# A change to a kernel

A Trainium2 kernel in Tile. Each change is traced through the code before it is run; then its result is given, and at the end why.

## The inputs

From the reference program:

~~~python
D_MODEL = 1024
BATCH = 1
SEQ = 1024
DEPTH = 2
DEC_BATCH = 1
DEC_SEQ = 1024
PAST_LEN = 128
N_EVEN = (DEPTH + 1) // 2
N_ODD = DEPTH // 2
EPS = 1e-5
D_SSD = D_MODEL
SSD_HEAD_DIM = 64
SSD_HEADS = D_SSD // SSD_HEAD_DIM
SSD_GROUPS = 2
SSD_STATE = 64
SSD_CHUNK = 128
D_CONV = 5
CONV_CH = D_SSD + 2 * SSD_GROUPS * SSD_STATE
D_ATT = D_MODEL
DA_HEAD_DIM = 64
DA_HEADS = D_ATT // (2 * DA_HEAD_DIM)
Q_BLOCK = 128
N_BUCKETS = 32
MAX_DISTANCE = 128
IN_AB = D_SSD + CONV_CH + 2 * SSD_HEADS + 4 * D_ATT
D_AB = D_SSD + D_ATT
D_S5 = D_MODEL
S5_GROUP = 16
S5_GROUPS = D_S5 // S5_GROUP
S5_STATE = 64
IN_C = 2 * D_S5
kernel_name = 'hybrid_ssd_diffattn_s5_encoder'
_first_inputs = setup_inputs
_narrow_inputs = setup_inputs
~~~

The reference program's inputs, by name, type and shape:

~~~text
x_prompt: float32 [1, 1024, 1024]
x_sample: float32 [1, 1024, 1024]
norm_w: float32 [2, 1024]
final_norm_w: float32 [1024]
rel_bias: float32 [32, 8]
w_in_ab: float32 [1, 1024, 6432]
conv_w: float32 [1, 5, 1280]
conv_b: float32 [1, 1280]
ssd_dt_bias: float32 [1, 2, 16]
ssd_A_log: float32 [1, 2, 16]
ssd_D: float32 [1, 16]
ssd_norm_w: float32 [1, 1024]
diff_lambda: float32 [1, 4, 64]
diff_subln_w: float32 [1, 128]
w_out_ab: float32 [1, 2048, 1024]
w_in_c: float32 [1, 1024, 2048]
s5_lambda_re: float32 [1, 2, 64, 64]
s5_lambda_im: float32 [1, 2, 64, 64]
s5_log_dt: float32 [1, 2, 64]
s5_B_re: float32 [1, 64, 64, 16]
s5_B_im: float32 [1, 64, 64, 16]
s5_C_re: float32 [1, 2, 64, 16, 64]
s5_C_im: float32 [1, 2, 64, 16, 64]
s5_D: float32 [1, 1024]
w_glu: float32 [1, 1024, 1024]
b_glu: float32 [1, 1024]
w_out_c: float32 [1, 1024, 1024]
~~~

## The kernel

This version passes the check below. Parts that the changes do not touch are left out, as marked.

~~~python
import math
from contextlib import ExitStack, contextmanager
import numpy as np
import concourse.bass as bass
import concourse.bacc as bacc
import concourse.tile as tile
from concourse import mybir
from concourse.bass_utils import run_bass_kernel_spmd
from concourse.masks import make_identity
F32 = mybir.dt.float32
F32R = mybir.dt.float32r
BF16 = mybir.dt.bfloat16
I32 = mybir.dt.int32
AF = mybir.ActivationFunctionType
AL = mybir.AluOpType
AX = mybir.AxisListType
PSUM = bass.MemoryType.PSUM
DRAM = bass.MemoryType.DRAM
S = 1024
D = 1024
NT = 8
H_SSD = 16
H_ATT = 8
EPS = 1e-5
VPRIO = 1000000
EVD, EVS, EVG = 5, 6, 8
SLATE = 400
EB, ACOMB = 4, 2
HFAST = True
WB, WR, AR = 18, 3, 2
ALOD = (1, 3)
TOPL = 2048
LOD = ()
LOD = ()
GACT = 8
TENG = (0, 0)
MENG = (0, 1)
SENG = (0, 0, 0, 1, 0, 0)
MB, TB, BB, HB, XB, INK = 2, 3, 3, 3, 3, 1
Z0, X0, DT0, Q0, K0, V0, G0 = 0, 1024, 2304, 2336, 3360, 4384, 5408
BUCKET_EDGES = (8, 12, 16, 23, 32, 46, 64, 91)
def bucket_onehot():
    rel = np.arange(-1023, 1024)
    n = np.abs(rel)
    b = np.where(n < 8, n, 7 + sum((n >= e).astype(np.int64) for e in BUCKET_EDGES))
    b = b + np.where(rel > 0, 16, 0)
    oh = np.zeros((32, TOPL), np.float32)
    oh[b, np.arange(2047)] = 1.0
    return oh
class Kern:
    def __init__(self, ctx, tc, ins, outs):
        self.ctx, self.tc, self.nc = ctx, tc, tc.nc
        self.i = ins
        self.outs = outs
        self.n = 0
        self.queue = []
        self.dram = ctx.enter_context(tc.tile_pool(name="dram", bufs=1, space=DRAM))
        self.const = ctx.enter_context(tc.tile_pool(name="const", bufs=1))
        self.wp = ctx.enter_context(tc.tile_pool(name="wp", bufs=1))
        self.ap_ = ctx.enter_context(tc.tile_pool(name="actp", bufs=1))
        self.io = ctx.enter_context(tc.tile_pool(name="io", bufs=1))
        self.ps = ctx.enter_context(tc.tile_pool(name="ps", bufs=1, space=PSUM))
    def nm(self, p):
        self.n += 1
        return f"{p}_{self.n}"
    def dt_(self, shape, name, dt=F32):
        return self.dram.tile(shape, dt, tag=name, name=name)
    def ct(self, shape, name, dt=F32):
        return self.const.tile(shape, dt, tag=name, name=name)
    def psq(self):
        return self.ps.tile([128, 512], F32, tag="q", name=self.nm("q"), bufs=3)
    def psv(self):
        return self.ps.tile([128, 512], F32, tag="pv", name=self.nm("pv"), bufs=1)
    def pst(self):
        return self.ps.tile([128, 512], F32, tag="tr", name=self.nm("tr"), bufs=2)
    def psd(self):
        t = self.cur["ps"]
        return self.ps.tile([128, 512], F32, tag=t, name=self.nm(t), bufs=2)
    def hot(self):
        return self.tc.high_priority(offset=0)
    @contextmanager
    def stream(self, vec, pool=None, bufs=0):
        old = getattr(self, "cur", None)
        self.cur = dict(ps="tr" if vec else "dn", px="v" if vec else "p", ev=(pool, bufs))
        if vec:
            with self.tc.high_priority(offset=VPRIO):
                yield
        else:
            yield
        self.cur = old
    def dma(self, out, in_):
        self.nc.sync.dma_start(out=out, in_=in_)
    def mm(self, out, l, r, start, stop):
        self.nc.tensor.matmul(out, lhsT=l, rhs=r, start=start, stop=stop)
    def tt(self, out, a, b, op, eng=None):
        (eng or self.nc.vector).tensor_tensor(out=out, in0=a, in1=b, op=op)
    def stt(self, out, a, sc, b, op0, op1):
        self.nc.vector.scalar_tensor_tensor(out=out, in0=a, scalar=sc, in1=b, op0=op0, op1=op1)
    def ts(self, out, a, s1, op0, s2=None, op1=None):
        if op1 is None:
            self.nc.vector.tensor_scalar(out=out, in0=a, scalar1=s1, scalar2=None, op0=op0)
        else:
            self.nc.vector.tensor_scalar(out=out, in0=a, scalar1=s1, scalar2=s2, op0=op0, op1=op1)
    def act(self, out, in_, func=AF.Copy, **kw):
        self.nc.scalar.activation(out=out, in_=in_, func=func, **kw)
    def tp(self, out, in_, n=128):
        self.nc.tensor.transpose(out, in_, self.ident[:n, :n])
    C4 = dict(ab=2, E=3, G=2, x=2, y=4)
    def c4(self, sp, tag, shape=(128, 1024)):
        n = int(np.prod(shape[1:]))
        t = sp.tile([128, 1028 if tag == "ab" else 1024], F32, tag=tag, name=self.nm(tag), bufs=self.C4[tag])
        t = t[:shape[0], :n]
        if len(shape) == 3:
            t = t.rearrange("p (a b) -> p a b", b=shape[2])
        return t
    def rsqrt(self, pool, src, n, mul, add, extra=None, tag="rs", fast=False):
        nc = self.nc
        tag = self.cur["px"] + tag
        x = pool.tile([128, n], F32, tag=tag + "x", name=self.nm("rsx"), bufs=2)
        i_ = pool.tile([128, n], I32, tag=tag + "i", name=self.nm("rsi"), bufs=2)
        y = pool.tile([128, n], F32, tag=tag + "y", name=self.nm("rsy"), bufs=2)
        u = pool.tile([128, n], F32, tag=tag + "u", name=self.nm("rsu"), bufs=2)
        if extra is None:
            self.ts(x, src, mul, AL.mult, add, AL.add)
        else:
            self.stt(x, src, mul, extra, AL.mult, AL.add)
        self.ts(i_, x.bitcast(I32), 1, AL.logical_shift_right)
        self.ts(y.bitcast(I32), i_, -1, AL.mult, 0x5F3759DF, AL.add)
        if not fast:
            g = nc.gpsimd
            for _ in range(3):
                self.tt(u, y, y, AL.mult, g)
                self.tt(u, u, x, AL.mult, g)
                g.tensor_scalar(out=u, in0=u, scalar1=-0.5, scalar2=1.5, op0=AL.mult, op1=AL.add)
                self.tt(y, y, u, AL.mult, g)
            return y
        self.ts(x, x, -0.5, AL.mult)
        for _ in range(3):
            if n == 1:
                self.stt(u, y, x, y, AL.mult, AL.mult)
            else:
                self.tt(u, y, y, AL.mult)
                self.tt(u, u, x, AL.mult)
            self.stt(y, u, 1.5, y, AL.add, AL.mult)
        return y
    def setup(self):
# ... lines 147 to 149 left out
        def mask(name, cm, pat, base):
            t = self.ct([128, 128], name)
            nc.gpsimd.affine_select(out=t, in_=self.ones, pattern=[[pat, 128]], channel_multiplier=cm,
                                    base=base, compare_op=AL.is_ge, fill=0.0)
            return t
# ... lines 155 to 159 left out
        with nc.allow_non_contiguous_dma(reason="small"):
# ... lines 161 to 166 left out
            self.dma(self.snw, i["ssd_norm_w"][0].rearrange("(b p) -> p b", p=128))
            self.cb = self.ct([128, 10], "cb")
            self.dma(self.cb, i["conv_b"][0].rearrange("(b p) -> p b", p=128))
            self.gb = self.ct([128, 8], "gb")
            self.dma(self.gb, i["b_glu"][0].rearrange("(b p) -> p b", p=128))
        self.ts(self.cw, self.cw, 0.5, AL.mult)
        self.ts(self.cb, self.cb, 0.5, AL.mult)
        self.ts(self.gb, self.gb, 0.5, AL.mult)
        self.subw = self.ct([128, 1], "subw")
        with nc.allow_non_contiguous_dma(reason="small"):
# ... lines 177 to 186 left out
        with self.tc.tile_pool(name="lam", bufs=1) as p:
            lq = p.tile([128, 4, 64], F32, tag="lq", name="lq")
            self.dma(lq, i["diff_lambda"].rearrange("o a b -> o (a b)").to_broadcast([128, 256]))
            pr = p.tile([128, 2, 64], F32, tag="pr", name="lpr")
            self.tt(pr, lq[:, 0::2, :], lq[:, 1::2, :], AL.mult)
            sm = p.tile([128, 2], F32, tag="sm", name="lsm")
# ... lines 193 to 197 left out
    def setup_bias(self, pool):
        nc = self.nc
        oh = pool.tile([32, TOPL], F32, tag="oh", name="oh")
        self.dma(oh, self.i["onehot"])
        rb = pool.tile([32, 8], F32, tag="rb", name="rb")
        self.dma(rb, self.i["rel_bias"])
        bh = pool.tile([8, TOPL], F32, tag="bh", name="bh")
# ... lines 205 to 215 left out
    def tick(self):
        if self.queue:
            self.queue.pop(0)()
    def load_w(self, w, c0, k0=0):
        hi, lo = [], []
        for k in range(8):
            raw = self.wp.tile([128, 512], F32, tag="raw", name=self.nm("raw"), bufs=WR)
            self.dma(raw, w[k0 + k * 128:k0 + k * 128 + 128, c0:c0 + 512])
            h = self.wp.tile([128, 512], F32R, tag="whl", name=self.nm("wh"), bufs=WB)
            l = self.wp.tile([128, 512], F32R, tag="whl", name=self.nm("wl"), bufs=WB)
            self.act(h, raw)
            self.tt(l, raw, h.bitcast(F32), AL.subtract, None if k in LOD else self.nc.gpsimd)
            hi.append(h)
            lo.append(l)
        return hi, lo
    def slots(self):
        return [[None, None], [None, None]]
    def slot(self):
        return tuple(self.ap_.tile([128, 4, 512], F32R, tag="act", name=self.nm("ac"), bufs=8)
                     for _ in range(2))
    def load_half(self, sl, th, hf):
        for kq in range(2):
            a = sl[kq][hf] = self.slot()
            for k in range(4):
                raw = self.wp.tile([128, 512], F32, tag="ar", name=self.nm("ar"), bufs=AR)
                self.dma(raw, th[hf][4 * kq + k])
                self.act(a[0][:, k, :], raw)
                self.tt(a[1][:, k, :], raw, a[0][:, k, :].bitcast(F32), AL.subtract,
                        None if k in ALOD else self.nc.gpsimd)
    def load_slots(self, th):
        sl = self.slots()
        for hf in range(2):
            self.load_half(sl, th, hf)
        return sl
    def store_T(self, th, t, kq, f):
        c = slice((t % 4) * 128, (t % 4) * 128 + 128)
        self.dma(th[t // 4][4 * kq:4 * kq + 4, :, c].rearrange("k p t -> p k t"), f)
    def mm_fm(self, out, sl, w, cb, hf):
        hi, lo = w
        c = slice(cb * 128, cb * 128 + 128)
        for k in range(8):
            ah, al = sl[k // 4][hf]
            wh, wl = hi[k][:, c], lo[k][:, c]
            self.mm(out, wh, ah[:, k % 4, :], k == 0, False)
            self.mm(out, wh, al[:, k % 4, :], False, False)
            self.mm(out, wl, ah[:, k % 4, :], False, k == 7)
    def mm_tm(self, out, sl, w, t):
        hi, lo = w
        c = slice((t % 4) * 128, (t % 4) * 128 + 128)
        for k in range(8):
            ah, al = sl[k // 4][t // 4]
            wh, wl = hi[k], lo[k]
            self.mm(out, ah[:, k % 4, c], wh, k == 0, False)
            self.mm(out, ah[:, k % 4, c], wl, False, False)
            self.mm(out, al[:, k % 4, c], wh, False, k == 7)
    def tr_split(self, src, kq, hi, lo, cols):
        p = self.pst().rearrange("p (k t) -> p k t", t=128)
        for k in range(4):
            self.tp(p[:, k, :], src[:, (kq * 4 + k) * 128:(kq * 4 + k) * 128 + 128])
        self.split(p, hi[:, :, cols], lo[:, :, cols])
    def split(self, p, hi, lo, scale=1.0):
        self.act(hi, p, AF.Copy, scale=scale)
        if isinstance(scale, float) and scale == 1.0:
            self.tt(lo, p, hi.bitcast(F32), AL.subtract)
        else:
            self.stt(lo, p, scale, hi.bitcast(F32), AL.mult, AL.subtract)
    def sumsq(self, x, acc, j=None):
        if j is None:
            j = self.io.tile([128, x.free_size()], BF16, tag=self.cur["px"] + "junk", name=self.nm("junk"), bufs=1)
        self.act(j, x, AF.Square, accum_out=acc)
    def small(self, n, tag="sm"):
        return self.io.tile([128, n], F32, tag=self.cur["px"] + tag, name=self.nm(tag), bufs=4)
    def tr_split2(self, src, hi, lo, cols, scale=1.0, wcol=None, ps=None):
        p = (ps or self.psd)().rearrange("p (k t) -> p k t", t=128)
        for k in range(4):
            self.tp(p[:, k, :], src[:, k * 128:k * 128 + 128])
        if wcol is None:
            self.split(p, hi[:, :, cols], lo[:, :, cols], scale)
        else:
            q = src.rearrange("p (k t) -> p k t", t=128)
            self.tt(q, p, wcol.unsqueeze(2).to_broadcast([128, 4, 128]), AL.mult)
            self.act(hi[:, :, cols], q)
            self.tt(lo[:, :, cols], q, hi[:, :, cols].bitcast(F32), AL.subtract, self.nc.gpsimd)
    def norm_first(self, sl, x, nw, p):
        wb = p.tile([128, 1024], F32, tag="wb", name="wb", bufs=1)
        self.dma(wb, nw.unsqueeze(0).to_broadcast([128, 1024]))
        jk = p.tile([128, 1024], BF16, tag="jk", name="jk", bufs=1)
        for hf in range(2):
            a = [self.slot(), self.slot()]
            sl[0][hf], sl[1][hf] = a
            xt = p.tile([128, 4, 1024], F32, tag="xt", name=self.nm("xt"), bufs=2)
            ss = p.tile([128, 4], F32, tag="ss", name=self.nm("ss"), bufs=2)
# ... lines 308 to 312 left out
            for t in range(4):
                for kq in range(2):
# ... lines 315 to 320 left out
                    self.split(q, a[kq][0][:, :, o], a[kq][1][:, :, o])
    def norm_rows(self, sl, rows, nw, r, ps=None):
        x = {}
        def load(t):
            x[t] = [self.ev(), self.ev()]
            for kq in range(2):
                self.dma(x[t][kq], rows(t)[:, kq * 512:kq * 512 + 512])
        def scale(t):
            for kq in range(2):
                self.ts(x[t][kq], x[t][kq], r(t), AL.mult)
        def one(t):
            hf, c = t // 4, slice((t % 4) * 128, (t % 4) * 128 + 128)
            if t % 4 == 0:
                sl[0][hf], sl[1][hf] = self.slot(), self.slot()
            for kq in range(2):
                self.tr_split2(x[t][kq], sl[kq][hf][0], sl[kq][hf][1], c, wcol=nw[:, 4 * kq:4 * kq + 4], ps=ps)
        def first(t):
            with self.tc.high_priority(offset=VPRIO):
                if t == 0:
                    load(t)
                    scale(t)
                if t < 7:
                    load(t + 1)
                one(t)
                if t < 7:
                    scale(t + 1)
        return [lambda t=t: first(t) for t in range(8)]
    def ev(self, dt=F32):
        pool, bufs = self.cur["ev"]
        return pool.tile([128, 512], dt, tag="ev", name=self.nm("ev"), bufs=bufs)
    def silu2(self, p, out):
        th = self.ev()
        self.act(th, p, AF.Tanh, scale=0.5)
        self.stt(out, th, 1.0, p, AL.add, AL.mult)
    def scratch(self, s):
# ... lines 356 to 359 left out
        for nb in range(2):
            for n in ("v", "g", "z"):
                d[n, nb] = self.dt_([8, 128, 512], f"{n}{s}_{nb}")
        for b in range(11):
            d["xr", b] = self.dt_([128, 1024], f"xr{s}_{b}")
        for a in range(2):
            d["u", a] = self.dt_([1024, 512], f"u{s}_{a}")
        for nb in range(2):
            d["x2", nb] = self.dt_([8, 128, 512], f"x2{s}_{nb}")
        d["xs"] = self.dt_([8, 128, 8, 128], f"xs{s}")
        for n in ("ys", "ya", "hg", "yc"):
            d[n] = [self.dt_([8, 128, 512], f"{n}{s}_{hf}") for hf in range(2)]
        d["acs"] = self.dt_([2, 8, 16, 128], f"acs{s}")
        for c in range(7):
            d["hb", c] = self.dt_([128, 512], f"hb{s}_{c}")
# ... lines 375 to 385 left out
        for blk in (2, 0, 1):
# ... lines 387 to 400 left out
    def conv(self, s, d, sp, x):
        dtT = x["dtT"] = self.c4(sp, "y", (32, 1024))
        self.dma(dtT, d["xr", 10][0:32])
        for b in (8, 9, 0, 1, 2, 3, 4, 5, 6, 7):
# ... lines 405 to 416 left out
            else:
                n = "BT" if b == 8 else "CT"
                o = x[n] = sp.tile([128, 1024], F32, tag=n, name=self.nm(n), bufs=1)
                oT = x["B"] = sp.tile([128, 8, 128], F32, tag="Bt", name=self.nm("Bt"), bufs=1) if b == 8 else x["B"]
# ... lines 421 to 431 left out
    def proj_qk(self, s, sl, d):
        w = self.i["w_in_ab"][0]
        for which, c0 in (("q", Q0), ("k", K0)):
            for blk in range(2):
                ww = self.load_w(w, c0 + blk * 512)
                for cb in range(4):
                    h = blk * 4 + cb
                    for hf in range(2):
# ... lines 440 to 447 left out
                        yield 5.2
    def proj_tm(self, s, sl, d, which, c0, nxt=None):
        w = self.i["w_in_ab"][0]
        for nb in range(2):
# ... lines 452 to 466 left out
    def ssd_dt(self, x, d, sp):
        nc = self.nc
        SH = (128, 2, 8, 16)
        def t(n, shape=SH):
            return sp.tile(list(shape), F32, tag="dt_" + n, name=self.nm(n), bufs=1)
# ... lines 472 to 485 left out
        self.act(ef, ef, AF.Exp, scale=-1.0)
# ... lines 487 to 501 left out
        def sums(lf, lb):
            p = self.pst()
            for dr, l in ((0, lf), (1, lb)):
                self.mm(p[:, dr * 128:dr * 128 + 128], l, a[:, dr].rearrange("p c h -> p (c h)"), True, True)
            return p[:, 0:256]
# ... lines 507 to 526 left out
    def load_x(self, d, c, sp):
        xc = self.c4(sp, "x", (128, 16, 64))
        self.dma(xc.rearrange("p h e -> p (h e)"), d["xs"][c].rearrange("p b e -> p (b e)"))
        return xc
    def ssd_state(self, x, xc, c, dr, sp):
        xw = self.c4(sp, "y", (128, 16, 64))
        self.tt(xw, xc, x["w"][:, dr, c].unsqueeze(2).to_broadcast([128, 16, 64]), AL.mult)
        p = self.pst()
        for g in range(2):
            self.mm(p[64 * g:64 * g + 64, :], x["B"][:, c, 64 * g:64 * g + 64],
                    xw[:, 8 * g:8 * g + 8, :], True, True)
        return p
    def ssd(self, s, x, d, sp):
# ... lines 540 to 542 left out
        for c in range(7, 0, -1):
# ... lines 544 to 546 left out
            Hn = sp.tile([128, 8, 64], F32, tag="Hf", name=self.nm("Hb"), bufs=2)
# ... lines 548 to 557 left out
        for c in range(8):
            xc = self.load_x(d, c, sp)
            ct = slice(c * 128, c * 128 + 128)
            M = []
            for g in range(2):
                hs = slice(8 * g, 8 * g + 8)
                gr = slice(64 * g, 64 * g + 64)
                AB = []
# ... lines 566 to 570 left out
                E = AB[1]
# ... lines 572 to 578 left out
                P = sp.tile([128, 2, 128], F32, tag="P", name=self.nm("P"), bufs=1)
                self.tt(P[:, 0, :], cb[:, 0:128], self.UI, AL.mult)
                self.tt(P[:, 1, :], cb[:, 0:128], self.LI, AL.mult)
                G = []
# ... lines 583 to 599 left out
            if c < 7:
                Hbc = sp.tile([128, 8, 64], F32, tag="Hbl", name=self.nm("Hbl"), bufs=1)
# ... lines 602 to 624 left out
            if c < 7:
                p = self.ssd_state(x, xc, c, 0, sp)
                pv = p.rearrange("p (h e) -> p h e", e=64)
                Hn = sp.tile([128, 8, 64], F32, tag="Hf", name=self.nm("Hf"), bufs=2)
# ... lines 629 to 642 left out
    def ssd_out(self, ys, c, yf, zt, sp):
# ... lines 644 to 647 left out
        for kq in range(2):
            f = sp.tile([128, 4, 128], F32, tag="yf", name=self.nm("yf"), bufs=2)
# ... lines 650 to 657 left out
    def head(self, s, h, d, hp):
        nc = self.nc
        nb, hc = h // 4, slice((h % 4) * 128, (h % 4) * 128 + 128)
        Kt = {}
        for m in (1, 0):
            Kt[m] = hp.tile([128, 1024], F32R, tag="K", name=self.nm("K"), bufs=3)
# ... lines 664 to 671 left out
        V = {}
        for q in range(2):
            vr = hp.tile([128, 4, 128], F32, tag="Vr", name=self.nm("Vr"), bufs=1)
            self.dma(vr, d["v", nb][q * 4:q * 4 + 4, :, hc].rearrange("k p e -> p k e"))
            for n in ("vh", "vl"):
                V[n, q] = hp.tile([128, 4, 128], F32R, tag="V", name=self.nm("V"), bufs=4)
            VENG = nc.gpsimd
            VENG.tensor_copy(out=V["vh", q], in_=vr)
            self.tt(V["vl", q], vr, V["vh", q].bitcast(F32), AL.subtract, VENG)
        s0 = hp.tile([128, 8], F32, tag="s0", name=self.nm("s0"), bufs=2)
        for half in range(2):
            oall = hp.tile([128, 4, 128], F32, tag="oall", name=self.nm("oall"), bufs=2)
            ssq = hp.tile([128, 4], F32, tag="ssq", name=self.nm("ssq"), bufs=2)
            gt = hp.tile([128, 4, 128], F32, tag="gt", name=self.nm("gt"), bufs=2)
            w0 = 512 if half == 0 else 0
            Tb = hp.tile([128, 1408], F32, tag=f"Tb{half}", name=self.nm("Tb"), bufs=1)
            self.dma(Tb, bass.AP(tensor=tk.tensor, offset=tk.offset + 127 + w0, ap=[[TOPL - 1, 128], [1, 1408]]))
            self.dma(gt, d["g", nb][half * 4:half * 4 + 4, :, hc].rearrange("k p e -> p k e"))
            for blk in range(2):
                b = half * 2 + blk
                qc = slice(b * 256, b * 256 + 256)
                Q = []
                for m in range(2):
                    q = hp.tile([128, 256], F32R, tag=f"Q{m}", name=self.nm("Q"), bufs=2)
# ... lines 696 to 699 left out
                Ql = hp.tile([128, 256], F32R, tag="Ql", name=self.nm("Ql"), bufs=2)
                self.dma(Ql.bitcast(F32), d["q", h][1, :, qc])
                wT = {}
                for q in range(2):
                    for n in ("h", "l"):
                        wT[n, q] = hp.tile([128, 4, 256], F32R, tag="wT", name=self.nm("wT"), bufs=4)
                for t2 in range(2):
                    t = b * 2 + t2
                    cq = slice(t2 * 128, t2 * 128 + 128)
                    E = []
                    st = hp.tile([128, 8], F32, tag="st", name=self.nm("st"), bufs=4)
                    for m in (1, 0):
                        mr = slice(64 * m, 64 * m + 64)
                        e = hp.tile([128, 1024], F32, tag="e", name=self.nm("e"), bufs=EB)
# ... lines 714 to 747 left out
                oT = hp.tile([128, 256], F32, tag="oT", name=self.nm("oT"), bufs=1)
# ... lines 749 to 759 left out
    def head_out(self, ya, h, half, oall, ssq, s0, gt, hp):
        s2 = hp.tile([128, 4], F32, tag="s2", name=self.nm("s2"), bufs=2)
# ... lines 762 to 767 left out
        py = self.psv()
        for t4 in range(4):
            self.tp(py[:, t4 * 128:t4 * 128 + 128], oall[:, t4, :])
        f = oall.rearrange("p a b -> p (a b)")
        self.act(f, py, AF.Copy, scale=self.subw)
        self.dma(ya[half][h], f)
    def flush(self):
        if self.pending is not None:
            next(self.pending, None)
    def out0(self, s, d, part, x, sl1=None):
        sl = self.load_slots(d[("ys", "ya")[part]])
        if part == 1:
            ss = self.io.tile([128, 2, 8], F32, tag="oss", name=self.nm("oss"), bufs=2)
# ... lines 781 to 783 left out
        for nb in range(2):
            c = slice(nb * 512, nb * 512 + 512)
            ww = self.load_w(self.i["w_out_ab"][0], nb * 512, part * 1024)
            for t in range(8):
# ... lines 788 to 798 left out
                if nb == 1:
                    if t % 4 == 3:
                        h = slice(t - 3, t + 1)
                        self.tt(ss[:, 0, h], ss[:, 0, h], ss[:, 1, h], AL.add)
                        r[t // 4] = self.rsqrt(self.io, ss[:, 0, h], 4, 1.0 / D, EPS, tag="or", fast=True)
                    if t >= 5:
                        nxt.pop(0)()
        if part == 1:
            self.queue += nxt
    def s5_setup(self, p):
        nc, i = self.nc, self.i
        def t(n, shape, dt=F32, bufs=1):
            return p.tile(list(shape), dt, tag="m_" + n, name=self.nm(n), bufs=bufs)
# ... lines 812 to 827 left out
        def v():
            k[0] += 1
            return t(f"v{k[0]}", (128, 64))
        mag, th, r, n = v(), v(), v(), v()
# ... lines 832 to 834 left out
        MG = 12582912.0
# ... lines 836 to 846 left out
        def poly(out, co):
            self.ts(out, q2, co[0], AL.mult)
            for c in co[1:]:
                self.stt(out, out, c, q2, AL.add, AL.mult)
# ... lines 851 to 854 left out
        for _ in range(2):
# ... lines 856 to 886 left out
        for _ in range(2):
# ... lines 888 to 951 left out
        NP = 4
        for q in range(32 // NP):
# ... lines 954 to 997 left out
            for qq in range(NP // 2):
# ... lines 999 to 1010 left out
                if qi % 8 == 0:
                    KA = t("KA", (128, 8, 240), bufs=2)
                KS = KA[:, qi % 8]
# ... lines 1014 to 1029 left out
    def proj_1(self, s, d, sl):
        for blk in range(4):
            ww = self.load_w(self.i["w_in_c"][0], blk * 512)
            for t in range(8):
                p = self.psd()
                o = self.ev()
                if blk < 2:
                    self.mm_tm(p, sl, ww, t)
                    self.act(o, p)
                    self.dma(d["u", blk][t * 128:t * 128 + 128], o)
                else:
                    hf, cb = t // 4, t % 4
                    self.mm_fm(p, sl, ww, cb, hf)
                    th = self.ev()
                    self.act(th, p, AF.Tanh, scale=0.5)
                    nat = lambda ap: ap.rearrange("p (c t) -> p c t", t=8)
                    self.stt(o.rearrange("p (t c) -> p c t", t=8), nat(th), 1.0, nat(p), AL.add, AL.mult)
                    self.dma(d["zT", (blk - 2) * 4 + cb][:, :, hf * 64:hf * 64 + 64],
                             o.rearrange("p (t c) -> p t c", t=8))
                self.tick()
    def s5_turns(self, p):
        self.TAB = self.dt_([128, 32, 2, 2, 128], "TAB")
        for g8 in range(8):
            eng = self.nc.gpsimd if TENG[g8 % 2] else self.nc.vector
            T = p.tile([128, 2, 8, 128], F32, tag=f"tab{g8 % 2}", name=self.nm("tab"), bufs=2)
            tmp = p.tile([128, 2, 8, 64], F32, tag=f"tmp{g8 % 2}", name=self.nm("tmp"), bufs=1)
            for x in range(2):
                self.act(T[:, x, :, 0], self.w8[x][:, 8 * g8:8 * g8 + 8])
            n = 1
            while n < 128:
                wr, wi = (T[:, x, :, n - 1].unsqueeze(2).to_broadcast([128, 8, n]) for x in range(2))
                br, bi = T[:, 0, :, 0:n], T[:, 1, :, 0:n]
                u, v = tmp[:, 0, :, 0:n], tmp[:, 1, :, 0:n]
                orr, oi = T[:, 0, :, n:2 * n], T[:, 1, :, n:2 * n]
                self.tt(u, bi, wi, AL.mult, eng)
                self.tt(orr, br, wr, AL.mult, eng)
                self.tt(orr, orr, u, AL.subtract, eng)
                self.tt(v, bi, wr, AL.mult, eng)
                self.tt(oi, br, wi, AL.mult, eng)
                self.tt(oi, oi, v, AL.add, eng)
                n *= 2
            p0 = 16 * (g8 // 4) + 8 * (g8 % 2)
            for x in range(2):
                self.dma(self.TAB[:, p0:p0 + 8, x, (g8 // 2) % 2, :], T[:, x])
    def s5_in(self, a, q, d, sp):
        u = sp.tile([128, 16, 8, 16], F32, tag="u", name=self.nm("u"), bufs=2)
        rows = d["u", a].rearrange("(c t) (g f) -> t c g f", t=8, g=2)
        for t in range(8):
            if t % 2 == 0:
                r2 = self.ev()
            r = r2[:, t % 2 * 256:t % 2 * 256 + 256]
            self.dma(r.rearrange("p (g f) -> p g f", g=2), rows[t][:, :, q * 128:q * 128 + 128])
            self.act(u[:, :, t, :], r.rearrange("p (g c) -> p g c", c=16))
        return u.rearrange("p g t c -> p g (t c)")
    def s5_turn(self, U, xs):
        for x in xs:
            p = self.pst()
            for k in range(4):
                self.tp(p[:, k * 128:k * 128 + 128], U[:, 4 * x + k, :])
            self.act(U[:, 4 * x:4 * x + 4, :].rearrange("p g x -> p (g x)"), p)
    def s5_pair(self, pg, k, U, sp):
        nc = self.nc
        mi = sp.tile([128, 4, 128], F32, tag="mi", name=self.nm("mi"), bufs=MB)
        self.dma(mi, self.MIN[pg // 2][:, pg % 2])
        tab = sp.tile([128, 2, 2, 128], F32, tag="tab", name=self.nm("tab"), bufs=TB)
        self.dma(tab, self.TAB[:, pg])
        p = self.pst()
        for x in range(4):
            self.mm(p[:, x * 128:x * 128 + 128], mi[:, x, :], U[:, 8 * (x // 2) + k, :], True, True)
        b = sp.tile([128, 2, 2, 128], F32, tag="b", name=self.nm("b"), bufs=BB)
        m = sp.tile([128, 2, 2, 128], F32, tag="m", name=self.nm("m"), bufs=BB)
        cs, sn = (tab[:, x].unsqueeze(2).to_broadcast([128, 2, 2, 128]) for x in range(2))
        G, E = nc.gpsimd, SENG
        e = lambda i: G if E[i] else None
        pv = p.rearrange("p (x c) -> p x c", c=128)
        bv = b.rearrange("p g r c -> p (g r) c")
        self.act(bv[0:64], pv[0:64])
        self.act(bv[64:128], pv[64:128, :, ::-1])
        self.tt(m, b, sn, AL.mult, e(0))
        self.tt(b, b, cs, AL.mult, e(1))
        self.tt(b[:, :, 0], b[:, :, 0], m[:, :, 1], AL.add, e(2))
        self.tt(b[:, :, 1], b[:, :, 1], m[:, :, 0], AL.subtract, e(2))
        for gp in range(2):
            g = 32 * (pg // 16) + 16 * gp + pg % 16
            r8 = self.r8[:, g:g + 1].to_broadcast([128, 128])
            for x in range(2):
                nc.vector.tensor_tensor_scan(out=m[:, gp, x], data0=r8, data1=b[:, gp, x], initial=0.0,
                                             op0=AL.mult, op1=AL.add)
        self.tt(b, m, sn, AL.mult, e(3))
        self.tt(m, m, cs, AL.mult, e(4))
        self.tt(m[:, :, 0], m[:, :, 0], b[:, :, 1], AL.subtract, e(5))
        self.tt(m[:, :, 1], m[:, :, 1], b[:, :, 0], AL.add, e(5))
        X = self.X[pg % len(self.X)]
        mv, Xv = (t.rearrange("p g r c -> p (g r) c") for t in (m, X))
        self.act(Xv[0:64, :, 1:128], mv[0:64, :, 0:127])
        self.act(Xv[64:128, :, 0:127], mv[64:128, :, 126::-1])
        return X
    def s5_unit(self, a, q, U, d, sp, between):
        hq = [sp.tile([128, 8, 128], F32, tag="hq", name=self.nm("hq"), bufs=HB) for _ in range(2)]
        for k in range(8):
            gi = q * 8 + k
            pg = a * 16 + gi
            X = self.s5_pair(pg, k, U, sp)
            if k % 4 == 0:
                ps = [self.psq(), self.psq()]
            mo = sp.tile([128, 4, 128], F32, tag="mo", name=self.nm("mo"), bufs=MB)
            self.dma(mo, self.MOUT[pg // 4][:, pg % 4])
            tm = sp.tile([128, 2, 128], F32, tag="tm", name=self.nm("tm"), bufs=MB)
            self.dma(tm, self.T[a][gi])
            for gp in range(2):
                o = ps[gp].rearrange("p (t k c) -> p k t c", t=8, k=4)[:, k % 4]
                self.mm(o, U[:, 8 * gp + k, :], tm[:, gp, :], True, False)
                for ri in range(2):
                    self.mm(o, X[:, gp, ri, :], mo[:, 2 * gp + ri, :], False, ri == 1)
            if k % 4 == 3:
                for gp in range(2):
                    w = self.ev()
                    self.act(w, ps[gp], AF.Square, scale=math.sqrt(0.044715))
                    self.stt(w, w, 1.0, ps[gp], AL.add, AL.mult)
                    self.act(w, w, AF.Tanh, scale=math.sqrt(2.0 / math.pi))
                    self.stt(hq[gp][:, :, (k - 3) * 16:(k + 1) * 16], w.rearrange("p (t f) -> p t f", t=8), 1.0,
                             ps[gp].rearrange("p (t f) -> p t f", t=8), AL.add, AL.mult)
            for f in between.pop(k, ()):
                f()
        def late(gp, hf):
            kf = a * 4 + gp * 2 + q
            p = self.pst()
            for t4 in range(4):
                self.tp(p[:, t4 * 128:t4 * 128 + 128], hq[gp][:, hf * 4 + t4, :])
            f = self.ev()
            self.act(f, p, AF.Copy, scale=0.5)
            self.dma(d["hg"][hf][kf], f)
        return [lambda gp=gp, hf=hf: late(gp, hf) for gp in range(2) for hf in range(2)]
    def s5(self, d, sp):
        self.X = [sp.tile([128, 2, 2, 128], F32, tag=f"X{x}", name=self.nm("X"), bufs=1) for x in range(XB)]
        for X in self.X:
            self.nc.gpsimd.memset(X[0:64, :, :, 0], 0.0)
            self.nc.gpsimd.memset(X[64:128, :, :, 127], 0.0)
        U = self.s5_in(0, 0, d, sp)
        self.s5_turn(U, range(4))
        late = []
        for un in range(4):
            nxt = []
            between = {1 + i: [f] for i, f in enumerate(late)}
            if un < 3:
                between.setdefault(INK, []).append(lambda: nxt.append(self.s5_in((un + 1) // 2, (un + 1) % 2, d, sp)))
                for x in range(4):
                    between.setdefault(4 + x, []).append(lambda x=x: self.s5_turn(nxt[0], [x]))
            late = self.s5_unit(un // 2, un % 2, U, d, sp, between)
            if nxt:
                U = nxt[0]
        for f in late:
            f()
    def glu(self, s, d, big=None):
        sl = self.load_slots(d["hg"])
        sy = None
        if big:
            sy = [[tuple(big.tile([128, 4, 512], F32R, tag="yc", name=self.nm("yc"), bufs=8) for _ in range(2))
                   for _ in range(2)] for _ in range(2)]
        g = self.nc.gpsimd
        for nb in range(2):
            ww = self.load_w(self.i["w_glu"][0], nb * 512)
            for t in range(8):
                hf, cb = t // 4, t % 4
                kf = nb * 4 + cb
                hh, hl = (a[:, cb, :].bitcast(F32) for a in sl[nb][hf])
                y, z, th = self.ev(), self.ev(), self.ev()
                self.dma(z, d["zT", kf][:, hf * 4:hf * 4 + 4, :].rearrange("p t c -> p (t c)"))
                self.tt(y, hh, hl, AL.add, g)
                self.tt(y, y, z, AL.mult, g)
                p = self.psd()
                self.mm_fm(p, sl, ww, cb, hf)
                self.act(th, p, AF.Tanh, scale=0.5, bias=self.gb[:, kf:kf + 1])
                self.stt(y, th, 1.0, y, AL.add, AL.mult)
                if big:
                    self.split(y, sy[nb][hf][0][:, cb, :], sy[nb][hf][1][:, cb, :], 0.25)
                else:
                    self.act(y, y, AF.Copy, scale=0.25)
                    self.dma(d["yc"][hf][kf], y)
        return sy
    def keep(self):
        a = [self.ap_.tile([128, 4, 512], F32, tag="act", name=self.nm("kp"), bufs=8) for _ in range(5)]
        r = [t[:, j, :] for t in a for j in range(4)]
        return r[0:8], r[8:16], r[16:18]
    def out1(self, s, d, out, sl=None, keep=None):
        sl = sl or self.load_slots(d["yc"])
        rows = d["x1"].rearrange("(c t) f -> t c f", t=8)
        orow = out.rearrange("(c t) f -> t c f", t=8)
        ss = self.io.tile([128, 8, 2], F32, tag="fss", name=self.nm("fss"), bufs=2)
        fw = []
        for nb in range(2):
            c = slice(nb * 512, nb * 512 + 512)
            ww = self.load_w(self.i["w_out_c"][0], nb * 512)
            if nb == 1:
                for x in range(2):
                    fw.append(keep[2][x] if keep else self.ev())
                    self.dma(fw[x], self.i["final_norm_w"][x * 512:x * 512 + 512].unsqueeze(0)
                             .to_broadcast([128, 512]))
# ... lines 1228 to 1248 left out
    def result(g):
        while True:
            try:
                next(g)
            except StopIteration as e:
                return e.value
    @staticmethod
    def drain(g):
        for _ in g:
            pass
    def run(self):
        tc = self.tc
        xs = [self.i["x_prompt"][0], self.i["x_sample"][0]]
        d = [self.scratch(0), self.scratch(1)]
        def work(name, side="left"):
            return tc.tile_pool(name=name, bufs=1, side=side, reuse_waits="tile")
        def D0(s, sl, nxt=None):
            self.proj_fm(s, sl, d[s])
            for which, c0 in (("z", Z0), ("qk", 0), ("v", V0), ("g", G0)):
                if which == "qk":
                    self.drain(self.proj_qk(s, sl, d[s]))
                else:
                    self.proj_tm(s, sl, d[s], which, c0, nxt if which == "g" else None)
            self.queue += nxt or []
        @contextmanager
        def P(bufs, pool):
            with self.stream(False, pool, bufs):
                yield
        def V(name, f, bufs=0):
            with self.stream(True), work(name) as sp:
                self.cur["ev"] = (sp, bufs)
                f(sp)
        def ST(sp):
            self.setup_bias(sp)
        def MS(sp):
            self.drain(self.s5_setup(sp))
        def SS(s):
            def f(sp):
                x = {}
                self.drain(self.conv(s, d[s], sp, x))
                self.ssd_dt(x, d[s], sp)
                self.drain(self.ssd(s, x, d[s], sp))
            return f
        def HH(s):
            def f(sp):
                self.pending = None
                for h in range(8):
                    self.drain(self.head(s, h, d[s], sp))
                self.flush()
                self.flush()
            return f
        def S5(s):
            def f(sp):
                self.s5(d[s], sp)
            return f
        rx = self.ct([128, 8], "rx")
        def NR(sp):
            ss = sp.tile([128, 8], F32, tag="ss", name="ss1", bufs=1)
            for t in range(8):
                xt = sp.tile([128, 1024], F32, tag="x", name=self.nm("xt"), bufs=3)
                jk = sp.tile([128, 1024], BF16, tag="jk", name=self.nm("jk"), bufs=1)
                self.dma(xt, xs[1][t * 128:t * 128 + 128, :])
                self.sumsq(xt, ss[:, t:t + 1], jk)
            self.nc.vector.tensor_copy(out=rx, in_=self.rsqrt(sp, ss, 8, 1.0 / D, EPS, fast=True))
        def NF(sp):
            self.norm_first(sl0, xs[0], self.i["norm_w"][0], sp)
# ... lines 1315 to 1318 left out
        with tc.high_priority(offset=-SLATE):
# ... lines 1320 to 1351 left out
def build(nc, names_shapes, out_shapes):
    ins = {n: nc.dram_tensor(f"in_{n}_dram", sh, F32, kind="ExternalInput").ap() for n, sh in names_shapes}
    outs = [nc.dram_tensor(f"out_{i}_dram", sh, F32, kind="ExternalOutput").ap()
            for i, sh in enumerate(out_shapes)]
    with tile.TileContext(nc, schedule_with_timeline_sim=True) as tc:
        with ExitStack() as ctx:
            k = Kern(ctx, tc, ins, [o[0] for o in outs])
            k.run()
    return k
def kernel(**inputs):
    nc = bacc.Bacc("TRN2", target_bir_lowering=False, num_devices=1)
    arrays = {n: np.ascontiguousarray(a) for n, a in inputs.items()}
    arrays["onehot"] = bucket_onehot()
    build(nc, [(n, a.shape) for n, a in arrays.items()], [(1, S, D), (1, S, D)])
    nc.finalize()
    r = run_bass_kernel_spmd(nc, [{f"in_{n}_dram": a for n, a in arrays.items()}], core_ids=[0])
    return r.results[0]["out_0_dram"], r.results[0]["out_1_dram"]
~~~

## The check

Each version is built for the chip and then run in the instruction-level simulator with its race detector on. The run must end, and the outputs must be finite and agree with the reference within bounds. A version can fail by a data race, a semaphore race, a deadlock, NaN or inf, wrong values, a read of memory that it has not written, or a refusal by the build. The simulator fills memory that was never written with NaN and refuses most reads of bytes that still belong to an earlier tile. Tile gives a tile its slot at its first write; tiles of one tag take their slots in the order in which the code first writes them, while other ready work may be reordered; a deadlock over slots is found when the kernel is built.

## Change 1, to the kernel above

~~~diff
--- before.py
+++ after.py
@@ -36,7 +36,7 @@
 TENG = (0, 0)
 MENG = (0, 1)
 SENG = (0, 0, 0, 1, 0, 0)
-MB, TB, BB, HB, XB, INK = 2, 3, 3, 3, 3, 1
+MB, TB, BB, XB, INK = 2, 3, 3, 3, 1
 Z0, X0, DT0, Q0, K0, V0, G0 = 0, 1024, 2304, 2336, 3360, 4384, 5408
 BUCKET_EDGES = (8, 12, 16, 23, 32, 46, 64, 91)
 def bucket_onehot():
@@ -168,7 +168,8 @@
             self.cb = self.ct([128, 10], "cb")
             self.dma(self.cb, i["conv_b"][0].rearrange("(b p) -> p b", p=128))
             self.gb = self.ct([128, 8], "gb")
-            self.dma(self.gb, i["b_glu"][0].rearrange("(b p) -> p b", p=128))
+            for c in range(16):
+                self.dma(self.gb[8 * c:8 * c + 8], i["b_glu"][0].rearrange("(b i c) -> c i b", i=8, c=16)[c])
         self.ts(self.cw, self.cw, 0.5, AL.mult)
         self.ts(self.cb, self.cb, 0.5, AL.mult)
         self.ts(self.gb, self.gb, 0.5, AL.mult)
@@ -216,15 +217,22 @@
     def tick(self):
         if self.queue:
             self.queue.pop(0)()
-    def load_w(self, w, c0, k0=0):
+    def load_w(self, w, c0, k0=0, rows=False, cols=False):
         hi, lo = [], []
         for k in range(8):
             raw = self.wp.tile([128, 512], F32, tag="raw", name=self.nm("raw"), bufs=WR)
-            self.dma(raw, w[k0 + k * 128:k0 + k * 128 + 128, c0:c0 + 512])
+            r = w[k0 + k * 128:k0 + k * 128 + 128, c0:c0 + 512]
+            if rows:
+                r = bass.AP(tensor=r.tensor, offset=r.offset, ap=[[r.ap[0][0], 16], [16 * r.ap[0][0], 8], [1, 512]])
+            self.dma(raw, r)
             h = self.wp.tile([128, 512], F32R, tag="whl", name=self.nm("wh"), bufs=WB)
             l = self.wp.tile([128, 512], F32R, tag="whl", name=self.nm("wl"), bufs=WB)
-            self.act(h, raw)
-            self.tt(l, raw, h.bitcast(F32), AL.subtract, None if k in LOD else self.nc.gpsimd)
+            hv, lv, hr = h, l, h.bitcast(F32)
+            if cols:
+                raw = raw.rearrange("p (b i c) -> p b c i", i=8, c=16)
+                hv, lv, hr = (x.rearrange("p (b c i) -> p b c i", i=8, c=16) for x in (hv, lv, hr))
+            self.act(hv, raw)
+            self.tt(lv, raw, hr, AL.subtract, None if k in LOD else self.nc.gpsimd)
             hi.append(h)
             lo.append(l)
         return hi, lo
@@ -238,7 +246,8 @@
             a = sl[kq][hf] = self.slot()
             for k in range(4):
                 raw = self.wp.tile([128, 512], F32, tag="ar", name=self.nm("ar"), bufs=AR)
-                self.dma(raw, th[hf][4 * kq + k])
+                src = th[hf][4 * kq + k]
+                self.dma(raw if len(src.shape) == 2 else raw.rearrange("p (t x) -> p t x", x=128), src)
                 self.act(a[0][:, k, :], raw)
                 self.tt(a[1][:, k, :], raw, a[0][:, k, :].bitcast(F32), AL.subtract,
                         None if k in ALOD else self.nc.gpsimd)
@@ -362,12 +371,15 @@
                 d[n, nb] = self.dt_([8, 128, 512], f"{n}{s}_{nb}")
         for b in range(11):
             d["xr", b] = self.dt_([128, 1024], f"xr{s}_{b}")
-        for a in range(2):
-            d["u", a] = self.dt_([1024, 512], f"u{s}_{a}")
+        for b in range(8):
+            d["u", b] = self.dt_([8, 16, 8, 128], f"u{s}_{b}")
+            d["hT", b] = self.dt_([8, 16, 8, 128], f"hT{s}_{b}")
+        d["hg"] = [[d["hT", b].rearrange("t c i x -> (c i) t x")[:, 4 * hf:4 * hf + 4, :] for b in range(8)]
+                   for hf in range(2)]
         for nb in range(2):
             d["x2", nb] = self.dt_([8, 128, 512], f"x2{s}_{nb}")
         d["xs"] = self.dt_([8, 128, 8, 128], f"xs{s}")
-        for n in ("ys", "ya", "hg", "yc"):
+        for n in ("ys", "ya", "yc"):
             d[n] = [self.dt_([8, 128, 512], f"{n}{s}_{hf}") for hf in range(2)]
         d["acs"] = self.dt_([2, 8, 16, 128], f"acs{s}")
         for c in range(7):
@@ -1028,24 +1040,24 @@
                     self.dma(self.T[a][:, tt * 16:tt * 16 + 16, gp, :],
                              Kd[g0:g0 + 16, :, (7 - tt) * 16:(7 - tt) * 16 + 128])
     def proj_1(self, s, d, sl):
+        nat = lambda ap: ap.rearrange("p (c t) -> p c t", t=8)
         for blk in range(4):
-            ww = self.load_w(self.i["w_in_c"][0], blk * 512)
+            ww = self.load_w(self.i["w_in_c"][0], blk * 512, cols=True)
             for t in range(8):
+                hf, cb = t // 4, t % 4
                 p = self.psd()
+                self.mm_fm(p, sl, ww, cb, hf)
                 o = self.ev()
+                ov = o.rearrange("p (t c) -> p c t", t=8)
                 if blk < 2:
-                    self.mm_tm(p, sl, ww, t)
-                    self.act(o, p)
-                    self.dma(d["u", blk][t * 128:t * 128 + 128], o)
+                    self.act(ov, nat(p))
+                    dst = d["u", blk * 4 + cb].rearrange("t c i x -> (c i) t x")
                 else:
-                    hf, cb = t // 4, t % 4
-                    self.mm_fm(p, sl, ww, cb, hf)
                     th = self.ev()
                     self.act(th, p, AF.Tanh, scale=0.5)
-                    nat = lambda ap: ap.rearrange("p (c t) -> p c t", t=8)
-                    self.stt(o.rearrange("p (t c) -> p c t", t=8), nat(th), 1.0, nat(p), AL.add, AL.mult)
-                    self.dma(d["zT", (blk - 2) * 4 + cb][:, :, hf * 64:hf * 64 + 64],
-                             o.rearrange("p (t c) -> p t c", t=8))
+                    self.stt(ov, nat(th), 1.0, nat(p), AL.add, AL.mult)
+                    dst = d["zT", (blk - 2) * 4 + cb]
+                self.dma(dst[:, :, hf * 64:hf * 64 + 64], o.rearrange("p (t c) -> p t c", t=8))
                 self.tick()
     def s5_turns(self, p):
         self.TAB = self.dt_([128, 32, 2, 2, 128], "TAB")
@@ -1072,21 +1084,10 @@
             for x in range(2):
                 self.dma(self.TAB[:, p0:p0 + 8, x, (g8 // 2) % 2, :], T[:, x])
     def s5_in(self, a, q, d, sp):
-        u = sp.tile([128, 16, 8, 16], F32, tag="u", name=self.nm("u"), bufs=2)
-        rows = d["u", a].rearrange("(c t) (g f) -> t c g f", t=8, g=2)
-        for t in range(8):
-            if t % 2 == 0:
-                r2 = self.ev()
-            r = r2[:, t % 2 * 256:t % 2 * 256 + 256]
-            self.dma(r.rearrange("p (g f) -> p g f", g=2), rows[t][:, :, q * 128:q * 128 + 128])
-            self.act(u[:, :, t, :], r.rearrange("p (g c) -> p g c", c=16))
-        return u.rearrange("p g t c -> p g (t c)")
-    def s5_turn(self, U, xs):
-        for x in xs:
-            p = self.pst()
-            for k in range(4):
-                self.tp(p[:, k * 128:k * 128 + 128], U[:, 4 * x + k, :])
-            self.act(U[:, 4 * x:4 * x + 4, :].rearrange("p g x -> p (g x)"), p)
+        u = sp.tile([128, 16, 128], F32, tag="u", name=self.nm("u"), bufs=2)
+        for gp in range(2):
+            self.dma(u[:, 8 * gp:8 * gp + 8, :], d["u", a * 4 + gp * 2 + q].rearrange("t c i x -> (t c) i x"))
+        return u
     def s5_pair(self, pg, k, U, sp):
         nc = self.nc
         mi = sp.tile([128, 4, 128], F32, tag="mi", name=self.nm("mi"), bufs=MB)
@@ -1125,7 +1126,6 @@
         self.act(Xv[64:128, :, 0:127], mv[64:128, :, 126::-1])
         return X
     def s5_unit(self, a, q, U, d, sp, between):
-        hq = [sp.tile([128, 8, 128], F32, tag="hq", name=self.nm("hq"), bufs=HB) for _ in range(2)]
         for k in range(8):
             gi = q * 8 + k
             pg = a * 16 + gi
@@ -1137,49 +1137,30 @@
             tm = sp.tile([128, 2, 128], F32, tag="tm", name=self.nm("tm"), bufs=MB)
             self.dma(tm, self.T[a][gi])
             for gp in range(2):
-                o = ps[gp].rearrange("p (t k c) -> p k t c", t=8, k=4)[:, k % 4]
-                self.mm(o, U[:, 8 * gp + k, :], tm[:, gp, :], True, False)
+                o = ps[gp][:, k % 4 * 128:k % 4 * 128 + 128]
+                self.mm(o, tm[:, gp, :], U[:, 8 * gp + k, :], True, False)
                 for ri in range(2):
-                    self.mm(o, X[:, gp, ri, :], mo[:, 2 * gp + ri, :], False, ri == 1)
+                    self.mm(o, mo[:, 2 * gp + ri, :], X[:, gp, ri, :], False, ri == 1)
             if k % 4 == 3:
                 for gp in range(2):
                     w = self.ev()
                     self.act(w, ps[gp], AF.Square, scale=math.sqrt(0.044715))
                     self.stt(w, w, 1.0, ps[gp], AL.add, AL.mult)
                     self.act(w, w, AF.Tanh, scale=math.sqrt(2.0 / math.pi))
-                    self.stt(hq[gp][:, :, (k - 3) * 16:(k + 1) * 16], w.rearrange("p (t f) -> p t f", t=8), 1.0,
-                             ps[gp].rearrange("p (t f) -> p t f", t=8), AL.add, AL.mult)
-            for f in between.pop(k, ()):
-                f()
-        def late(gp, hf):
-            kf = a * 4 + gp * 2 + q
-            p = self.pst()
-            for t4 in range(4):
-                self.tp(p[:, t4 * 128:t4 * 128 + 128], hq[gp][:, hf * 4 + t4, :])
-            f = self.ev()
-            self.act(f, p, AF.Copy, scale=0.5)
-            self.dma(d["hg"][hf][kf], f)
-        return [lambda gp=gp, hf=hf: late(gp, hf) for gp in range(2) for hf in range(2)]
+                    self.stt(w, w, 1.0, ps[gp], AL.add, AL.mult)
+                    self.dma(d["hT", a * 4 + gp * 2 + q].rearrange("t c i x -> (t c) i x")[:, k - 3:k + 1, :],
+                             w.rearrange("p (i x) -> p i x", x=128))
+            if k == INK:
+                between()
     def s5(self, d, sp):
         self.X = [sp.tile([128, 2, 2, 128], F32, tag=f"X{x}", name=self.nm("X"), bufs=1) for x in range(XB)]
         for X in self.X:
             self.nc.gpsimd.memset(X[0:64, :, :, 0], 0.0)
             self.nc.gpsimd.memset(X[64:128, :, :, 127], 0.0)
-        U = self.s5_in(0, 0, d, sp)
-        self.s5_turn(U, range(4))
-        late = []
+        U = [self.s5_in(0, 0, d, sp)]
         for un in range(4):
-            nxt = []
-            between = {1 + i: [f] for i, f in enumerate(late)}
-            if un < 3:
-                between.setdefault(INK, []).append(lambda: nxt.append(self.s5_in((un + 1) // 2, (un + 1) % 2, d, sp)))
-                for x in range(4):
-                    between.setdefault(4 + x, []).append(lambda x=x: self.s5_turn(nxt[0], [x]))
-            late = self.s5_unit(un // 2, un % 2, U, d, sp, between)
-            if nxt:
-                U = nxt[0]
-        for f in late:
-            f()
+            self.s5_unit(un // 2, un % 2, U[un], d, sp, lambda: un < 3 and U.append(
+                self.s5_in((un + 1) // 2, (un + 1) % 2, d, sp)))
     def glu(self, s, d, big=None):
         sl = self.load_slots(d["hg"])
         sy = None
@@ -1188,7 +1169,7 @@
                    for _ in range(2)] for _ in range(2)]
         g = self.nc.gpsimd
         for nb in range(2):
-            ww = self.load_w(self.i["w_glu"][0], nb * 512)
+            ww = self.load_w(self.i["w_glu"][0], nb * 512, rows=True, cols=True)
             for t in range(8):
                 hf, cb = t // 4, t % 4
                 kf = nb * 4 + cb
@@ -1199,12 +1180,12 @@
                 self.tt(y, y, z, AL.mult, g)
                 p = self.psd()
                 self.mm_fm(p, sl, ww, cb, hf)
-                self.act(th, p, AF.Tanh, scale=0.5, bias=self.gb[:, kf:kf + 1])
+                self.act(th, p, AF.Tanh, scale=0.25, bias=self.gb[:, kf:kf + 1])
                 self.stt(y, th, 1.0, y, AL.add, AL.mult)
                 if big:
-                    self.split(y, sy[nb][hf][0][:, cb, :], sy[nb][hf][1][:, cb, :], 0.25)
+                    self.split(y, sy[nb][hf][0][:, cb, :], sy[nb][hf][1][:, cb, :], 0.125)
                 else:
-                    self.act(y, y, AF.Copy, scale=0.25)
+                    self.act(y, y, AF.Copy, scale=0.125)
                     self.dma(d["yc"][hf][kf], y)
         return sy
     def keep(self):
@@ -1219,7 +1200,7 @@
         fw = []
         for nb in range(2):
             c = slice(nb * 512, nb * 512 + 512)
-            ww = self.load_w(self.i["w_out_c"][0], nb * 512)
+            ww = self.load_w(self.i["w_out_c"][0], nb * 512, rows=True)
             if nb == 1:
                 for x in range(2):
                     fw.append(keep[2][x] if keep else self.ev())
~~~

### Trace

**Step 1. The diff, hunk by hunk.**
- Constants: `HB` goes.
- setup: `gb` `[128, 8]` is filled by 16 DMAs of 8 partitions each.
- `load_w`: `rows` makes a permuted DRAM AP; `cols` permutes the columns of `h` and `l` (tags `raw`, `whl`).
- `load_half`: accepts a 3-D source (tag `ar`).
- scratch: `u` becomes eight `[8,16,8,128]` DRAM tiles, with eight `hT` likewise; `d["hg"]` becomes views of `hT`.
- `proj_1`: all four `blk` use `mm_fm` with `cols=True`, where `blk < 2` used `mm_tm`.
- `s5_in`: two direct DMAs; `s5_turn` goes.
- `s5_unit`/`s5`: `hq` and `late` go, matmul operands swap, `ps` columns become contiguous, `w` is stored to `hT`, and `between` is one callable.
- `glu`: permuted weights, scales 0.25 and 0.125. `out1`: `rows=True`.

**Step 2. Permutation.** With `cols`, the input view `p (b i c) -> p b c i` and the output view `p (b c i) -> p b c i` put original column 16i+c of a 128-block at 8c+i. Column 17 (i=1, c=1) goes to 9. With `rows`, the AP `[[row,16],[16*row,8],[1,512]]` sends partition 8c+i to row c+16i, the same map. For `gb`, `"(b i c) -> c i b"[c]` is `[8, 8]` and lands at partitions 8c..8c+7: `gb[8c+i, b] = b_glu[128b+16i+c]`. The three agree.

The source `[16,8,512]` meets a tile `[128,512]`. Does a DMA take differing shapes of equal count? The passing `self.dma(lq, ...to_broadcast([128, 256]))` fills a `[128, 4, 64]` tile, so equal counts are accepted there; the element order here is partition-major on both sides.

**Step 3. Operand legality.** `hv`, `lv`, `raw` and `hr` have three free dims (4, 16, 8), all in SBUF. The passing `self.tt(m, b, sn, ...)` on `[128, 2, 2, 128]`, some of them on GpSimd, uses as many. No GpSimd operand is in PSUM. In `proj_1`, ScalarE reads `p` from PSUM and writes F32 to SBUF. The last `stt` reads one PSUM tensor, `ps[gp]`, which keeps to the Trainium skill's limit of one PSUM input for VectorE.

**Step 4. S5 layout.** `ov` stores token 8c+t at column t*64+c, and the DMA puts hf 0 at x 0..63 and hf 1 at 64..127. `s5_in` reads `(t c) i x`, so partition (t, channel), group i, chunk x: the old `U` after its transposes. Block `a*4+gp*2+q` matches the old column slice gp*256+q*128 of half a. Swapping lhsT and rhs yields (t c) by chunk, and `hT` receives groups k-3..k. `load_half` then reads `(c i) t x`, t in 4hf..4hf+3, giving columns t*128+x as before.

**Step 5. PSUM accumulation.** Each `o` is 128 columns of one 2 KiB bank, and four k share the bank. Per k and gp the order is start, add, add; k=1's start comes after k=0's last add in the code. The Trainium skill's PSUM page says a `first_mm` clears the bits of the whole bank on its quadrants but leaves data, so a finished group survives. Tile keeps bank-level dependencies, and two TensorE instructions keep queue order, so k=1's start is not pulled ahead. The suspicion does not hold.

**Step 6. Scales and slots.** `hT` lacks the old factor 0.5, so `p` doubles; 0.25·p plus the halved bias is the old argument, and 0.125 replaces 0.25 because `y` also doubles. Tag `u` has two slots: unit un holds `U[un]`, and at k=1 `U[un+1]` takes the slot of `U[un-1]`, whose last reader was unit un-1. `U[un]` exists before each call.

**Step 7. Who writes what `proj_1` now reads first?** Old code at `blk` 0 ran `self.mm_tm(p, sl, ww, t)`, which reads only `c = slice((t % 4) * 128, ...)`: token tile t alone. New code runs `self.mm_fm(p, sl, ww, cb, hf)`, which reads `ah[:, k % 4, :]`: all 512 tokens of the half, so at t=0 it needs token tiles 0, 1, 2 and 3.

The writers are the closures of `norm_rows`: `one(t)` calls `tr_split2(..., c, ...)`, which writes only the 128 columns of tile t. `out0` issues them in its `nb == 1` pass: `if t >= 5: nxt.pop(0)()` runs at t=5, 6, 7, so closures 0, 1, 2. Then `self.queue += nxt` leaves 3, 4, 5, 6, 7 for `tick`. `nxt`'s definition is in left-out lines; its use with `sl1` and the eight closures that `norm_rows` returns fit this count.

**Step 8. `proj_1` by hand.** `self.tick()` stands at the end of each iteration.
- blk 0, t=0: closures 0..2 have been issued. Old: reads tile 0, present. New: reads columns 0..511 of `sl[k // 4][0]`; columns 384..511 have no writer yet. Closure 3 is issued only by the tick after this matmul group.
- t=1..3: closure 3 has been issued, so half 0 is complete.
- t=4: ticks so far are four, closures 3..6. `mm_fm` with hf=1 reads tiles 4..7; columns 384..511 await closure 7, issued by the tick after t=4.
- blk 2, t=0: the queue is long empty, which is why `mm_fm` was sound there.

Can the scheduler place closure 3 first? The dependency follows traced order: the matmul reads and the later `act`/`tt` write the same bytes, a write after a read, so the write waits for the matmul.

**Step 9. Could left-out lines of `run` drain the queue first?** Those lines are not printed. Tag `act` has `bufs=8`, and one full activation set takes all eight slots, so another projection cannot sit between `out0` and `proj_1` while `sl1` is live; only an explicit drain could. The tick in `proj_1` and the three early pops point to the five leftovers being meant for this loop.

**Step 10. What the bytes hold.** The slots of tag `act` previously held the slot set `out0` loaded. Tiles 0..2 claim the slot, but columns 384..511 are not written by the new tile. TensorE reads bytes of an earlier tile, which the simulator refuses.

**Step 11. Weighing.** Layout, scaling, slots and PSUM grouping hold. The fault is `mm_fm` at `blk` 0, t=0 reading token tile 3 before its closure is issued, with the same at t=4 for tile 7. It holds on every schedule unless an unprinted drain precedes `proj_1`. The forecast is a refused read of memory not yet written by its tile.

Verdict before the run: it reads memory that it has not written, or goes out of bounds (chance of passing: 17 in 100).

### Result

The version read memory that it had not written, or went out of bounds.

~~~text
RuntimeError: Attempt to read data for sbuf tensor ac_3670_19110 (id: 2646) accessed memory that's potentially conflicting with
  - ac_3547_18479 (line 242, 
~~~

## Trying a fix

Steps 7, 8 and 10 found this fault: `ac_3670_19110` and `ac_3547_18479` are two tiles of tag `act`, made in `slot`, and bytes of the first still belong to the second. Which read failed stays unsaid in the cut message; the first `mm_fm` in `proj_1`, one closure early, is likely.

~~~diff
--- before.py
+++ after.py
@@ -1041,4 +1041,6 @@
                              Kd[g0:g0 + 16, :, (7 - tt) * 16:(7 - tt) * 16 + 128])
     def proj_1(self, s, d, sl):
+        while self.queue:
+            self.tick()
         nat = lambda ap: ap.rearrange("p (c t) -> p c t", t=8)
         for blk in range(4):
~~~

Closures 3 to 7 are now issued before the first `mm_fm`, so both halves have writers ahead of their readers, even if older entries stand first in the queue. Closure 4 takes `act` slots whose readers in `out0` are already issued. The closures' `ev` and PSUM tiles now come without those of `proj_1` between them, a small slot risk. The larger one is a value fault in the S5 or GLU layout that the refused read hid. Chance of passing: 82 in 100.

The patched version passed the check.

The pass confirms that the missing producers were the fault and that the check finds no second one behind the refused read. The patch cures it: the `while` loop issues the leftover closures of `norm_rows` before the first `mm_fm`. It gives up their interleaving with the matmuls, and `self.tick()` at the end of the loop finds an empty queue. The count of leftovers rests on left-out lines. The patched version was not run on a chip.

## Why change 1 failed

The rule, that most reads of bytes that still belong to an earlier tile are refused, comes from the stated check; that this read is among them, from the message. Before the change `mm_tm` kept `blk` 0 safe: at trip t it reads only the 128 columns of tile t, whose closure had been issued by then.

A chip would be harmed as well (not run): the code traces the writes after the read, so the matmul would use stale activations.

The trace in hindsight. The real cause was reached. Steps 7 and 8 decided it: three pops against four token tiles per half, with the tick after the matmul. Recounted, the pops at t = 5, 6, 7, the leftovers 3 to 7 and closure 7 in the tick after t = 4 agree with the printed code. Step 7 inferred the definition of `nxt`, which stands in left-out lines, step 9 guessed that `run` does not drain the queue, and step 10 guessed that the old bytes were those `out0` loaded. That draining the queue in `proj_1` was enough bears out the first two as far as this fault needs, though not the exact number left; the message names another `ac` tile as the earlier holder but not what filled it. The closed points on layout, scales and PSUM agree with the pass of the patched version, which keeps those lines.

To carry over. When a read grows wider in a loop that also issues its producers, check for each trip that every producer of the bytes it reads is issued before it.
